# A change to a kernel

A Trainium2 kernel in raw Bass. Each change is traced through the code before it is run; then its result is given, and at the end why.

## The inputs

From the reference program:

~~~python
D_MODEL = 1024
BATCH = 1
SEQ = 512
DEPTH = 2
GRID_W = 64
CTX_LEN = 256
N_MIXERS = 4
Q_BLOCK = 128
ROPE_BASE = 10000.0
EPS = 1e-6
F32 = jnp.float32
MLA_HEADS = 16
MLA_Q_RANK = 384
MLA_KV_RANK = 256
MLA_NOPE = 64
MLA_ROPE = 32
MLA_V = 64
MLA_WIDTH = MLA_HEADS * MLA_V
GLA_HEADS = 4
GLA_DK = D_MODEL // 2
GLA_DV = D_MODEL
GLA_GATE_RANK = 16
GLA_GATE_NORM = 16.0
GLA_CHUNK = 64
GQA_HEADS = 16
GQA_KV_HEADS = 4
GQA_HEAD_DIM = 64
GQA_WIDTH = GQA_HEADS * GQA_HEAD_DIM
SSD_INNER = 2 * D_MODEL
SSD_HEAD_DIM = 64
SSD_HEADS = SSD_INNER // SSD_HEAD_DIM
SSD_GROUPS = 4
SSD_STATE = 128
SSD_CONV = 5
SSD_CHUNK = 64
SSD_XBC = SSD_INNER + 2 * SSD_GROUPS * SSD_STATE
N_EVEN = (DEPTH + 1) // 2
N_ODD = DEPTH // 2
SSM_WIDTH = D_MODEL // 4
SSM_GROUP = 16
SSM_GROUPS = SSM_WIDTH // SSM_GROUP
SSM_STATE = 64
GMLP_WIDTH = D_MODEL - SSM_WIDTH
GMLP_HEAD = 128
GMLP_HEADS = GMLP_WIDTH // GMLP_HEAD
CHUNK = 128
EVEN_IN = SSM_WIDTH + 2 * GMLP_WIDTH
CONV_WIDTH = 3
D_FF = 2816
def setup_inputs(seed=0):
    out = dict(first_inputs(seed))
    for name, value in second_inputs(seed + 1).items():
        if name != "x":
            out[name + "_2"] = value
    return out
def setup_inputs(seed=0):
    import zlib
    import numpy as np
    out = dict(_drawn_inputs(seed))
    spreads = {}
    factors = {'mla_q_norm': 8.0,
     'mla_kv_norm': 8.0,
     'gla_b_gf': 4.978,
     'gla_b_gb': 5.019,
     'gla_o_norm': 3.257,
     's5_b_glu_2': 31.568}
    for name, (base, spread) in spreads.items():
        noise = np.random.default_rng([zlib.crc32(name.encode()), seed]).standard_normal(out[name].shape)
        drawn = base * np.exp(spread * noise) if base else spread * noise
        out[name] = __import__('jax').numpy.asarray(drawn.astype(out[name].dtype))
    for name, factor in factors.items():
        out[name] = (out[name] * factor).astype(out[name].dtype)
    return out
~~~

## The kernel

This version passes the check below. Parts that the changes do not touch are left out, as marked.

~~~python
from contextlib import ExitStack
import numpy as np
import concourse.bass as bass
from concourse import mybir
D, T, TC = 1024, 512, 256
N = T + TC
P = 128
KD = D // P
TX, TCX, TN = T // P, TC // P, N // P
H, NOPE, ROPE, HV = 16, 64, 32, 64
QR, KVR = 384, 256
GH, GK, GV = 4, 128, 256
GATE_NORM = 16.0
LEVELS = [1, 2, 4, 8, 16, 32, 64]
SG = 8
SW = D // 4
GM = 6
# ... lines 18 to 24 left out
BANKS2 = 4
# ... lines 26 to 43 left out
SPLITS += [("mix0", 8), ("gm", 6), ("s5", 2)]
# ... lines 45 to 48 left out
SAT, HAT, _at, _hat = {}, {}, 0, 0
for _n, _w in SPLITS:
    SAT[_n], HAT[_n] = _at, _hat
    _at += _w
    _hat += 0 if _n in LATE else _w
LAT = {n: 8 * i for i, n in enumerate(LATE)}
RESID = ["l0", "l1", "f1", "ev", "f00", "f01", "od", "f10", "f11"]
RAT = {n: 8 * i for i, n in enumerate(RESID)}
PAIRS = H // 2
UNITS = [(2 * p + i, q) for p in range(PAIRS) for q in range(TN) for i in range(2)]
NU = len(UNITS)
def unit_keys(q):
# ... lines 61 to 67 stand in the diff
    return [i for i, at in enumerate(places) if at == l]
class Plan:
    def __init__(self):
        self.index, self.free, self.first, self.count = {}, [], [], []
# ... lines 72 to 84 stand in the diff
                start, weights_n = self.first[self.index[again]], self.count[self.index[again]]
            else:
                weights_n = len(weights)
                for w in weights:
                    if len(self.split) % UT == 0:
                        self.units.append(("split", len(self.split) // UT))
                    self.split.append(w)
            self.first.append(start)
            self.count.append(weights_n)
            for i in range(start, start + weights_n):
                self.last[("split", i // UT)] = len(self.free) - 1
        def ada(layer, j, slots=None):
            for half in range(2):
                self.units.append(("raw", self.ada))
                self.last[("raw", self.ada)] = len(self.free)
                self.ada += 1
            tile(("ada", layer, j), [("arow", 12 * layer + j + 1)], slots=slots)
        def ada_t(layer, j, slots=None):
            tile(("adaT", layer, j), [("mod", 12 * layer + j + 1)], slots=slots)
        def ktiles(name, m, k=KD):
# ... lines 105 to 122 left out
        def queries0(h, slots=None):
            tile(("Q", h), [("q_nope", h + 1), ("q_rope", h + 1)], [("uq", k, h) for k in range(3)], slots=slots)
        def keys0(p, slots=None):
# ... lines 126 to 133 left out
            tile(("S", u), [("p", u + 1)], slots=[u % 2])
# ... lines 135 to 187 left out
        for m in range(8):
            tile(("l1", m), [("resid", RAT["l1"] + m + 1)], ktiles("wout1", m))
        norm("f1")
        norm("mix0")
        for m in range(2):
            tile(("su", m), [("su", m + 1)], ktiles("ein", m))
        for w in range(3):
            for j in SX_AT[w]:
                tile(("sx", j), [("sx", j + 1)])
            wt = [("ein", k, 8 + 2 * w + m) for k in range(KD) for m in range(2)]
# ... lines 198 to 210 stand in the diff
            for f in range(2):
                for j in range(FH):
                    tile(("up", l, f, j), [("conv", 4 * ((2 * l + f) * FH + j + 1))],
                         ktiles(f"up{l}", f * FH + j) + ktiles(f"up{l}", 2 * FH + f * FH + j))
                    if f == j == 0:
                        norm(f"ffn{l}")
                for m in range(8):
                    tile(("dn", l, f, m), [("resid", RAT[f"f{l}{f}"] + m + 1)],
                         [(f"dn{l}", f * FH + k, m) for k in range(FH)])
        ffn(0)
# ... lines 221 to 225 left out
        for m in range(8):
            tile(("od", m), [("resid", RAT["od"] + m + 1)], ktiles("oout", m))
# ... lines 228 to 230 left out
        self.unit_at = {u: i for i, u in enumerate(self.units)}
# ... lines 232 to 240 left out
PLAN = Plan()
class Serial:
    def __init__(self, engine, sem, own):
        self.engine, self.sem, self.own, self.counts = engine, sem, own, {}
    def __call__(self, instruction, name=None):
# ... lines 246 to 251 left out
def build(nc, a):
    fp32, fp22 = mybir.dt.float32, mybir.dt.float32r
    ALU, ACT, AX = mybir.AluOpType, mybir.ActivationFunctionType, mybir.AxisListType
    plan = PLAN
    ctx = ExitStack()
    sems = {}
    def sem(name):
        if name not in sems:
            sems[name] = ctx.enter_context(nc.semaphore("s_" + name))
        return sems[name]
    def sb(name, shape, dt=fp32):
        return ctx.enter_context(nc.sbuf_tensor(name, [P] + shape, dt))
    def place(at, name, shape, dt=fp32):
        scope = ExitStack()
        if at:
            scope.enter_context(nc.sbuf_tensor(f"before_{name}", [P, at], fp32))
        t = scope.enter_context(nc.sbuf_tensor(name, [P] + shape, dt))
        scope.close()
        return t
    with ctx:
# ... lines 272 to 274 left out
        X = sb("X", [KD, T])
# ... lines 276 to 278 left out
        sq = sb("sq", [3, N])
        acc, rstd = sb("acc", [N]), sb("rstd", [N])
# ... lines 281 to 295 left out
        small = place(34816, "small", [3, 8])
        Ahi, Alo = place(20992, "Ahi", [KD, N], fp22), place(27136, "Alo", [KD, N], fp22)
        gR, masks = place(33280, "gR", [N]), place(34048, "masks", [8, P])
        ghi, glo = place(2048, "ghi", [KD, T], fp22), place(6144, "glo", [KD, T], fp22)
        wg = place(10240, "wg", [2, 512])
        gv, S = place(11264, "gv", [TN, GV]), place(12800, "S", [2, 4, GV])
        ex = place(14848, "ex", [2, 2, T])
        gk, bF, nB = (place(16896 + N * i, n, [N]) for i, n in enumerate(["gk", "bF", "nB"]))
        kT = place(19200, "kT", [N])
        gG = place(19968, "gG", [2, T])
        gq, At, Am = (place(T * i, n, [T]) for i, n in enumerate(["gq", "At", "Am"]))
        edge = place(3 * T, "edge", [20])
        Fhi, Flo = place(0, "Fhi", [FH, T], fp22), place(5632, "Flo", [FH, T], fp22)
        cv = place(11264, "cv", [3, 2, T])
        tmp = place(33280, "tmp", [2, 2 * T])
        lB, lC = place(0, "lB", [2, 2, P]), place(512, "lC", [2, SG, 32])
        glw = place(1024, "glw", [2, SW])
        gmw, bs = place(1536, "gmw", [GM, P]), place(2304, "bs", [GM, P])
        U = place(3072, "U", [2, T])
        wS = place(4096, "wS", [TX, 2, SG, P])
        mst = place(12288, "mst", [TX])
# ... lines 317 to 330 stand in the diff
        split_at = []
        @block.sync
        def _(sy):
            ns = {}
            for c, (kind, i) in enumerate(plan.units):
                if c >= RAW:
                    was, j = plan.units[c - RAW]
                    if was == "split":
                        sy.wait_ge(sem("wlo"), j + 1)
                    else:
                        sy.wait_ge(sem("psum"), plan.last[(was, j)] + 1)
                sy.dma_start(raw[:, c % RAW, :], a["units"][c]).then_inc(sem(f"ld{c % RAW}"), 16)
            for k in range(KD):
                sy.wait_ge(sem("out"), k + 1)
                sy.dma_start(a["out"][:, k, :], X[:, k, :]).then_inc(sem("stored"), 16)
            sy.wait_ge(sem("stored"), 16 * KD)
        @block.tensor
        def _(pe):
            at = [0]
            def tile(key):
                n = plan.index[key]
                assert n == at[0], (key, n, at[0])
                at[0] += 1
                if plan.before[n] is not None:
                    for name, value in plan.free[plan.before[n]]:
                        pe.wait_ge(sem(name), value)
                return PS[plan.slot[n]]
            def done(last):
                last.then_inc(sem("psum"), 1)
            seen = [-1]
            def weights(key, i, n=P):
                w = plan.first[plan.index[key]] + i
                s, j = w // UT, w % UT
                if s > seen[0]:
                    pe.wait_ge(sem("wlo"), s + 1)
                    seen[0] = s
                return (x[:, s % CONV, j * P:j * P + n] for x in (whi, wlo))
            def product(out, stat, mov, first, last):
                (sh, sl), (mh, ml) = stat, mov
                nc.tensor.matmul(out, sh, mh, start=first, stop=False)
                nc.tensor.matmul(out, sh, ml, start=False, stop=False)
                return nc.tensor.matmul(out, sl, mh, start=False, stop=last)
            def linear(key, hi, lo, k_at, ready, cols, offset=0, ks=None, col0=0):
                ps = PS[plan.slot[plan.index[key]]]
                ks = ks or list(range(plan.count[plan.index[key]]))
                for i, k in enumerate(ks):
                    if ready is not None:
                        pe.wait_ge(sem("lo"), ready + i)
# ... lines 379 to 438 left out
            pe.wait_ge(sem("lo"), SAT["ckv"] + 2)
# ... lines 440 to 453 left out
                ps = tile(("S", u))
# ... lines 455 to 592 left out
            def s5_in(j):
                ps = tile(("sx", j))
# ... lines 595 to 597 left out
                for i in range(2):
                    last = nc.tensor.matmul(ps[:, i * T:(i + 1) * T], lB[r, j // 4, i, :], U[r, j // 4, :],
                                            start=True, stop=True)
                done(last)
            for m in range(2):
                tile(("su", m))
                done(linear(("su", m), Ahi, Alo, 0, SAT["mix0"] + 1, XO))
            for w in range(3):
                for j in SX_AT[w]:
                    s5_in(j)
                ps = tile(("mv", w))
                for t in range(TX):
                    for k in range(KD):
                        wt = tuple(weights(("mv", w), 2 * k, 2 * P))
                        tok = tuple(x[:, k, t * P:(t + 1) * P] for x in (Ahi, Alo))
                        last = product(ps[:, t * 256:(t + 1) * 256], tok, wt, k == 0, k == KD - 1)
                done(last)
# ... lines 615 to 644 stand in the diff
                for f in range(2):
                    for j in range(FH):
                        tile(("up", l, f, j))
                        for part in range(2):
                            last = linear(("up", l, f, j), *((Ahi, Alo) if l else (Bhi, Blo)), 0, SAT[f"ffn{l}"] + 1, XO, offset=KD * part,
                                          ks=list(range(KD)), col0=T * part)
                        done(last)
                        if f == j == 0:
                            norm(f"ffn{l}")
                    for m in range(8):
                        tile(("dn", l, f, m))
                        done(linear(("dn", l, f, m), Fhi, Flo, 0, SAT[f"act{l}{f}"] + 1, XO))
            ffn(0)
            for m in range(8):
                tile(("ch", m))
                for part in range(2):
                    last = linear(("ch", m), Ahi, Alo, 0, SAT["mix1"] + 1, XO, offset=KD * part,
                                  ks=list(range(KD)), col0=T * part)
                done(last)
# ... lines 664 to 674 left out
        def _(ac):
# ... lines 676 to 680 left out
            ac.dma_start(X[:, :, :], a["xT"]).then_inc(sem("xl"), 16)
            ac.dma_start(CX[:, :, :], a["ctxT"]).then_inc(sem("cl"), 16)
            nc.scalar.preload_act_table_set(LOG_EXP)
            do = Serial(ac, sem, "act")
            converted = [0]
            def convert(n):
                while converted[0] < plan.nsplit:
# ... lines 688 to 697 left out
                    if s >= CONV:
                        ac.wait_ge(sem("psum"), plan.last[("split", s - CONV)] + 1)
                    nc.scalar.activation(whi[:, s % CONV, :], raw[:, c % RAW, :], ACT.Copy).then_inc(sem("whi"), 1)
                    converted[0] += 1
                    split_at.append(n)
            def psum(key):
                n = plan.index[key]
                convert(n - 1)
                ac.wait_ge(sem("psum"), n + 1)
                if key[0] in EAGER:
                    convert(n)
                return PS[plan.slot[n]]
            def act(out, in_, f, bias=None, scale=1.0, sem_name=None, accum=None):
                kw = {} if accum is None else {"accum_out": accum}
                if bias is not None:
                    kw["bias"] = bias
                do(nc.scalar.activation(out, in_, f, scale=scale, **kw), sem_name)
            def squares(name, tiles, waits):
                i = NI[name]
                for k in range(NORMS[i][1]):
# ... lines 718 to 724 left out
                    for src, c0, c1 in tiles(k):
                        act(sq[:, g % 3, c0:c1], src, ACT.Square, sem_name="n_sq")
# ... lines 727 to 736 left out
            def high(dst):
                ac.wait_ge(sem("hf"), split[0] + 1)
                act(dst, hf[:, split[0] % 2, 0:dst.shape[-1]], ACT.Copy, sem_name="hi")
                split[0] += 1
            ac.wait_ge(sem("consts"), 64)
            ac.wait_ge(sem("cz"), 1)
            act(cnd[:, :, 0:2], v_("cond", 0, 16).rearrange("p (k c) -> p k c", c=2), ACT.Silu, sem_name="cnd")
# ... lines 744 to 752 left out
            for m in range(5):
                ps = psum(("c", m))
                act(craw[:, m, :], ps[:, 0:N], ACT.Copy, sem_name="craw")
            squares("cq", lambda k: [(craw[:, k, :], 0, N)], lambda k: [])
            squares("ckv", lambda k: [(craw[:, 3 + k, :], 0, N)], lambda k: [])
            for m in range(8):
                ps = psum(("gate0", m))
                act(gate0[:, m, :], ps[:, 0:N], ACT.Silu, sem_name="gate0")
# ... lines 761 to 770 left out
            ac.dma_start(acc[:, :], a["rope"]).then_inc(sem("rope"), 16)
            psum("kr")
            sc = float(NOPE + ROPE) ** -0.5
            def queries0(h):
                ps = psum(("Q", h))
                r = (slice(0, 64), slice(64, 128))[h % 2]
                act(Q[r, h // 2 % 2, h % 2, :], ps[r, 0:N], ACT.Copy, sem_name="q_nope")
# ... lines 778 to 783 left out
            for t in range(TN):
                ps = psum(("v", t))
                act(V[:, t, :], ps[:, :], ACT.Copy, sem_name="v")
            nc.scalar.preload_act_table_set(LOG_EXP)
            def softmax(u):
                n = P * len(unit_keys(UNITS[u][1]))
                ps = psum(("S", u))
                if u >= 3:
                    ac.wait_ge(sem("psum"), plan.index[("PT", u - 3)] + 1)
# ... lines 793 to 795 left out
            def normalise(u):
                ac.wait_ge(sem("rc"), u + 1)
                n = P * len(unit_keys(UNITS[u][1]))
                act(Pr[:, u % 3, 0:n], Pr[:, u % 3, 0:n], ACT.Copy, None, small[:, 2, u % 8:u % 8 + 1], "pn")
            def pair_high(p):
                ac.wait_ge(sem("og"), TN * p + TN)
                act(Ohi[:, p, :], gate0[:, p, :], ACT.Copy, sem_name="oh")
# ... lines 803 to 828 left out
            act(gR[0:32, :], ps[0:32, 0:N], ACT.Copy, sem_name="gr")
# ... lines 830 to 844 left out
            for h in range(GH):
                ps = psum(("gk", h))
                act(gk[:, :], ps[:, 0:N], ACT.Copy, sem_name="gk")
                for l in range(8):
                    for t in here(GV_AT, l):
                        ps = psum(("gv", h, t))
                        act(gv[:, 2 * t:2 * t + 2, :], ps[:, 0:T].rearrange("p (i v) -> p i v", i=2), ACT.Copy, sem_name="gv")
                    for m in here(GG_AT, l):
                        ps = psum(("gg", h, m))
                        act(gG[:, m, :], ps[:, 0:T], ACT.Copy, sem_name="gg")
# ... lines 855 to 857 left out
                act(edge[:, 10:20], edge[:, 0:10], ACT.Exp, sem_name="kx")
# ... lines 859 to 865 left out
                act(kT[:, :], ps[:, 0:N], ACT.Copy, sem_name="kT")
# ... lines 867 to 869 left out
                act(decayed_kT[1], ps[:, 0:N], ACT.Copy, sem_name="kT")
                act(gG[:, :, :], gG[:, :, :], ACT.Silu, sem_name="gs")
# ... lines 872 to 874 left out
                for m in range(2):
                    ps = psum(("go", h, m))
                    act(ex[:, 1, m, :], ps[:, 0:T], ACT.Copy, sem_name="go")
# ... lines 878 to 886 left out
            for t, n in [(lB, "lB"), (lC, "lC"), (glw, "glw")]:
                ac.dma_start(t[tuple([slice(None)] * len(t.shape))], a[n]).then_inc(sem("s5c"), 16)
            ac.wait_ge(sem("sp_a"), 1)
            act(sp[:, 1, :], v_("log_dt", 0, 8), ACT.Exp, sem_name="sp_b")
            ac.wait_ge(sem("sp_a"), 2)
            act(sp[:, 3, :], sp[:, 2, :], ACT.Exp, sem_name="sp_b")
            ac.wait_ge(sem("sp_a"), 3)
            act(sp[:, 7, :], sp[:, 6, :], ACT.Sin, sem_name="sp_b")
            act(sp[:, 8, :], sp[:, 9, :], ACT.Sin, sem_name="sp_b")
# ... lines 896 to 898 left out
            squares("f1", only, lambda k: [("resid", RAT["l1"] + k + 1)])
            for t, n in [(gmw, "gmw"), (bs, "bs")]:
                ac.dma_start(t[tuple([slice(None)] * len(t.shape))], a[n]).then_inc(sem("evc"), 16)
            root("f1")
            squares("mix0", only, lambda k: [("resid", RAT["f1"] + k + 1)])
            root("mix0")
            for k in range(KD):
                high(Ahi[:, k, 0:T])
            for m in range(2):
                ps = psum(("su", m))
                act(U[:, m, :], ps[:, 0:T], ACT.Copy, sem_name="su")
            for w in range(3):
                for j in SX_AT[w]:
                    psum(("sx", j))
                ps = psum(("mv", w))
                act(mV[:, :, w * 256:(w + 1) * 256], ps[:, :].rearrange("p (t v) -> p t v", t=TX),
                    ACT.Gelu_apprx_tanh, sem_name="mv")
            nc.scalar.preload_act_table_set(LOG_EXP)
            for t in range(TX):
# ... lines 918 to 936 stand in the diff
                i = NI[name]
                def ahead(k):
                    ac.wait_ge(sem("resid"), RAT[before] + k + 1)
                    act(hi[:, k, 0:T], X[:, k, :], ACT.Copy, None, v_(gain, k), "ah")
                    g3 = NK[i] + k - 3
                    j = max(x for x in range(len(NORMS)) if NK[x] <= g3)
# ... lines 943 to 949 stand in the diff
            def ffn(l):
                for f in range(2):
                    for r in range(FH + 2):
                        if r < FH:
                            ps = psum(("up", l, f, r))
                            if f == r == 0:
                                root(f"ffn{l}")
                            j = (2 * l + f) * FH + r
                            if j >= 3:
                                ac.wait_ge(sem("hf"), hf_of(j - 3))
                            ac.wait_ge(sem("scaled"), j + 1)
                            for part in range(2):
                                c = (part * 2 + f) * FH + r
                                act(cv[:, j % 3, part, :], ps[:, part * T:(part + 1) * T], ACT.Identity,
                                    v_(f"ffn_b{l}", c), v_(f"ffn_w{l}", 88 + c), "ca")
                        if 1 <= r <= FH:
                            j = (2 * l + f) * FH + r - 1
                            ac.wait_ge(sem("conv"), 4 * j + 4)
                            act(tmp[:, j % 2, 0:T], cv[:, j % 3, 0, :], ACT.Silu, sem_name="se")
# ... lines 969 to 976 left out
            for r in range(10):
                if r < 8:
# ... lines 979 to 984 left out
                    act(cv[:, r % 3, 0, :], ps[:, 0:T], ACT.Copy, sem_name="oc")
                if 1 <= r <= 8:
                    m = r - 1
                    ac.wait_ge(sem("ch"), m + 1)
                    act(tmp[:, m % 2, 0:T], cv[:, m % 3, 1, :], ACT.Identity, v_("od_b", m), v_("od_w", 16 + m), "oa")
                if r >= 2:
                    high(Fhi[:, r - 2, :])
            feed("ffn1", "ffn_g1", ("od",), "od", Ahi)
            ffn(1)
            for m in range(8):
                psum(("dn", 1, 1, m))
            squares("f2", only, lambda k: [("resid", RAT["f11"] + k + 1)])
            root("f2")
        @block.gpsimd
        def _(po):
            def add(h, l):
# ... lines 1001 to 1020 stand in the diff
                                        ALU.subtract).then_inc(sem("ol"), 1)
            def before_split(n):
                while lowered[0] < PAIRS and n >= plan.index[("PT", 12 * lowered[0] + 16) if lowered[0] < PAIRS - 1 else ("O", PAIRS - 1, TN - 1)]:
# ... lines 1024 to 1037 stand in the diff
                po.wait_ge(sem("whi"), s + 1)
                nc.gpsimd.tensor_tensor(wlo[:, s % CONV, :], raw[:, plan.unit_at[("split", s)] % RAW, :],
                                        whi[:, s % CONV, :].bitcast(fp32), ALU.subtract).then_inc(sem("wlo"), 1)
                if not masked and s * UT >= plan.first[plan.index[("mv", 0)]]:
                    masked = True
                    po.wait_ge(sem("evc"), 16 * 2)
                    nc.gpsimd.affine_select(out=gmw[:, :, :], in_=gmw[:, :, :], compare_op=ALU.is_ge, fill=0.0,
                                            base=0, pattern=[[0, GM], [1, P]], channel_multiplier=-1)\
                        .then_inc(sem("gmw"), 1)
        @block.vector
        def _(ve):
            do = Serial(ve, sem, "dve")
            TTi, TSi, STTi = nc.vector.tensor_tensor, nc.vector.tensor_scalar, nc.vector.scalar_tensor_tensor
            def tt(out, x, y, op, s=None):
                do(TTi(out, x, y, op), s)
            def ts(out, x, s1, s2, op0, op1=None, s=None):
                do(TSi(out, x, s1, s2, op0, op1) if op1 is not None else TSi(out, x, s1, None, op0), s)
            def stt(out, x, sc, y, op0, op1, s=None):
                do(STTi(out, x, sc, y, op0, op1), s)
            def psum(key):
                ve.wait_ge(sem("psum"), plan.index[key] + 1)
                return PS[plan.slot[plan.index[key]]]
            ADD, SUB, MUL, MAX, MIN = ALU.add, ALU.subtract, ALU.mult, ALU.max, ALU.min
            nsq = [0]
            def sums(name):
# ... lines 1063 to 1065 left out
                if i:
                    ve.wait_ge(sem("psum"), plan.index[("ss", NORMS[i - 1][0])] + 1)
                for k in range(1, k_):
                    ve.wait_ge(sem("n_sq"), nsq[0] + per * (k + 1))
# ... lines 1070 to 1074 left out
            def low():
                dst, i = waiting.pop(0)
                hi, lo = dst
                ve.wait_ge(sem("hi"), i + 1)
# ... lines 1079 to 1083 left out
            def queued(hi, lo):
                waiting.append(((hi, lo), made[0]))
                made[0] += 1
            def flush():
                while waiting:
                    low()
            def apply(name, src, gain, hi, lo, n, extra=None):
                i = NI[name]
                ve.wait_ge(sem("n_rs"), 2 * i + 2)
# ... lines 1093 to 1102 left out
            def modulated(name, layer, hi, lo):
                i = NI[name]
                ve.wait_ge(sem("n_rs"), 2 * i + 2)
                for k in range(KD):
                    b = to_split(N)
                    for c, (src, s) in enumerate([(X, slice(0, T)), (CX, slice(T, N))]):
                        tt(b[:, s], src[:, k, :], rstd[:, s], MUL)
                        ts(b[:, s], b[:, s], sc1[:, layer, 2 * k + c:2 * k + c + 1], mod[:, layer, 2 * k + c:2 * k + c + 1],
                           MUL, ADD, s="hf" if c else None)
# ... lines 1112 to 1125 left out
            ve.wait_ge(sem("consts"), 64)
# ... lines 1127 to 1134 left out
            ve.wait_ge(sem("craw"), 5)
# ... lines 1136 to 1144 left out
            ve.wait_ge(sem("rope"), 16)
# ... lines 1146 to 1164 left out
            def inverse(u):
                ve.wait_ge(sem("p"), u + 1)
                do(nc.vector.reciprocal(small[:, 2, u % 8:u % 8 + 1], small[:, 1, u % 8:u % 8 + 1]), "rc")
            def out(p, q):
                ps = psum(("O", p, q))
                g = gate0[:, p, q * P:(q + 1) * P]
                ve.wait_ge(sem("gate0"), p + 1)
# ... lines 1172 to 1179 left out
            for u in range(NU):
# ... lines 1181 to 1189 left out
                ps = psum(("PT", u))
                do(nc.vector.tensor_copy(PT[:, i, 0:n], ps[:, 0:n]), ("pta", "ptb")[i])
                if i:
                    if q in (1, 3) and p + 1 < PAIRS:
                        q_rope(2 * p + 2 + q // 2)
                    if q == 2 and p + 1 < PAIRS:
                        k_odd(p + 1)
                    if q in (0, 4):
                        ada(*more[2 * p + q // 4])
                    if q in (2, 5):
# ... lines 1200 to 1209 stand in the diff
                resid(("l0", m), m, mod[:, 0, 32 + 2 * m:33 + 2 * m])
                ps = psum(("l0", m))
                stt(CX[:, m, :], ps[:, T:N], mod[:, 0, 33 + 2 * m:34 + 2 * m], CX[:, m, :], MUL, ADD, "residc")
            sums("n1")
            modulated("n1", 1, Ahi, Alo)
            def decay(h, d):
                ps = psum((("gf", "gb")[d], h))
                b = (bF, nB)[d]
                ve.wait_ge(sem("g_log"), 6 * h + 3 * d + 1)
                ts(b[:, :], ps[:, 0:N], v_(("b_gf", "b_gb")[d], h), 0.0, ADD, MIN, s="g_min")
                ve.wait_ge(sem("g_log"), 6 * h + 3 * d + 3)
                tt(b[:, :], b[:, :], ex[:, d, :, :].rearrange("p a t -> p (a t)")[:, 0:N], SUB)
                pre = ex[:, 0, :, :].rearrange("p a t -> p (a t)")
                for c in range(5):
                    s = slice(c * P, (c + 1) * P) if c < 4 else slice(T, N)
                    w = s.stop - s.start
                    if d == 0:
                        do(nc.vector.tensor_tensor_scan(b[:, s], ones[:, 0:w], b[:, s], 0.0, MUL, ADD))
                    else:
                        do(nc.vector.tensor_tensor_scan(pre[:, s], ones[:, 0:w], b[:, s], 0.0, MUL, ADD))
# ... lines 1230 to 1232 left out
            for h in range(GH):
                ve.wait_ge(sem("kx"), 11 * h) if h else None
# ... lines 1235 to 1251 left out
                def masked(l):
# ... lines 1253 to 1256 left out
                    if l and h + l > 1:
                        ve.wait_ge(sem("ladd"), 7 * h + l - 1)
                    tt(dst, src, m, MUL, "lev")
                ve.wait_ge(sem("glc"), 32)
                exponents(1)
                masked(0)
                ve.wait_ge(sem("gk"), h + 1)
                for l in range(1, 8):
# ... lines 1265 to 1268 left out
                    ve.wait_ge(sem("lx"), 7 * h + l)
# ... lines 1270 to 1274 left out
                for d in range(2):
                    ve.wait_ge(sem("kx"), 11 * h + 6 + 5 * d)
                    e = ex[:, d, :, :].rearrange("p a t -> p (a t)")
                    tt(e[:, 0:N], e[:, 0:N], gk[:, :], MUL, "kd")
                for j in range(2):
                    ve.wait_ge(sem("qx"), 2 * h + j + 1)
# ... lines 1281 to 1297 left out
                ve.wait_ge(sem("gs"), h + 1)
# ... lines 1299 to 1304 left out
            ve.wait_ge(sem("s5c"), 16 * 3)
            lr, li = col(0), v_("lam_im", 0, 8)
            ts(lr, v_("lam_re", 0, 8), -1e-4, None, MIN, s="sp_a")
            ve.wait_ge(sem("sp_b"), 1)
# ... lines 1309 to 1323 left out
            ve.wait_ge(sem("sp_b"), 4)
# ... lines 1325 to 1350 left out
            do(nc.vector.tensor_copy(lC[:, 0, :, :], t0), "lZ")
# ... lines 1352 to 1356 left out
            for b in LEVELS:
                shape = [P, SG, b]
                cm, sm = (tab[:, i, :, b - 1:b].to_broadcast(shape) for i in range(2))
                cs, sn = (tab[:, i, :, 0:b] for i in range(2))
                t0, t1 = (tmp[:, 0, i * 512:i * 512 + SG * b].rearrange("p (g o) -> p g o", g=SG) for i in range(2))
                tt(t0, cs, cm, MUL)
                tt(t1, sn, sm, MUL)
                tt(tab[:, 0, :, b:2 * b], t0, t1, SUB)
                tt(t0, cs, sm, MUL)
                tt(t1, sn, cm, MUL)
                tt(tab[:, 1, :, b:2 * b], t0, t1, ADD, "tab")
            for m in range(6, 8):
                resid(("l1", m), m, mod[:, 1, 32 + 2 * m:33 + 2 * m])
            do(nc.vector.tensor_copy(step.rearrange("p (g t) -> p g t", g=SG), sp[:, 3, :].rearrange("p (g o) -> p g o", o=1).to_broadcast([P, SG, P])))
            do(nc.vector.memset(step.rearrange("p (g t) -> p g t", g=SG)[:, :, 0], 0.0))
            sums("f1")
            ve.wait_ge(sem("n_rs"), 2 * NI["f1"] + 2)
            for k in range(KD):
                stt(X[:, k, :], X[:, k, :], v_("final_g", k), rstd[:, 0:T], MUL, MUL, "resid")
            ts(small2[:, 0:1], eps1[:, 0:1], 1.0, None, MUL, s="n_use")
# ... lines 1377 to 1407 stand in the diff
                    tt(col(26), gr, ct, MUL)
                    tt(col(27), gi, st_, MUL)
                    tt(col(24), col(26), col(27), SUB)
                    tt(col(26), gi, ct, MUL)
                    tt(col(27), gr, st_, MUL)
                    tt(col(25), col(26), col(27), ADD)
                    for i in range(2):
# ... lines 1415 to 1437 stand in the diff
            flush()
            def feed(name, gain, end, hi, lo):
                i = NI[name]
                ve.wait_ge(sem("psum"), plan.index[("ss", NORMS[i - 1][0])] + 1)
                def ahead(k):
                    ve.wait_ge(sem("ah"), LAT[name] + k + 1)
                    stt(lo[:, k, 0:T], X[:, k, :], v_(gain, k), hi[:, k, 0:T].bitcast(fp32), MUL, SUB, "lo")
                    if k:
                        ve.wait_ge(sem("n_sq"), nsq[0] + k + 1)
                        g = NK[i] + k
# ... lines 1448 to 1454 stand in the diff
                nsq[0] += 8
            def used():
                ts(small2[:, 0:1], eps1[:, 0:1], 1.0, None, MUL, s="n_use")
            def scaled(ps, name):
                r2 = rstd[:, 0:T].rearrange("p (o t) -> p o t", o=1).to_broadcast([P, 2, T])
                both = ps[:, :].rearrange("p (o t) -> p o t", o=2)
                tt(both, both, r2, MUL, name)
            def ffn(l):
                for f in range(2):
                    for r_ in range(FH + 1):
                        if r_ < FH:
                            ps = psum(("up", l, f, r_))
                            j = (2 * l + f) * FH + r_
                            if f == r_ == 0:
                                ve.wait_ge(sem("n_rs"), 2 * NI[f"ffn{l}"] + 2)
# ... lines 1470 to 1472 left out
                            for part in range(2):
                                ve.wait_ge(sem("ca"), 2 * j + part + 1)
# ... lines 1475 to 1479 left out
                        if r_:
                            j = (2 * l + f) * FH + r_ - 1
                            ve.wait_ge(sem("se"), j + 1)
# ... lines 1483 to 1493 left out
            for r_ in range(9):
                if r_ < 8:
                    ps = psum(("ch", r_))
                    if r_ == 0:
                        ve.wait_ge(sem("n_rs"), 2 * NI["mix1"] + 2)
                    scaled(ps, "squared")
                    ve.wait_ge(sem("oc"), r_ + 1)
                    tt(cv[:, r_ % 3, 1, :], cv[:, r_ % 3, 0, :], ps[:, T:2 * T], MUL, "ch")
                if r_:
# ... lines 1503 to 1505 left out
                    ve.wait_ge(sem("oa"), m + 1)
# ... lines 1507 to 1519 left out
            ve.wait_ge(sem("n_rs"), 2 * NI["f2"] + 2)
# ... lines 1521 to 1548 left out
def _arrays(w):
# ... lines 1550 to 1595 left out
    lB, lC = np.zeros((P, 2, 2, P), np.float32), np.zeros((P, 2, SG, 32), np.float32)
    for j in range(SG):
        for g in range(2):
            for r, (b, c) in enumerate([("s5_b_re_2", "s5_c_re_2"), ("s5_b_im_2", "s5_c_im_2")]):
                at = 32 * (j % 4) + 16 * g
# ... lines 1601 to 1625 left out
~~~

## The check

Each version is built for the chip and then run in the instruction-level simulator with its race detector on. The run must end, and the outputs must be finite and agree with the reference within bounds. A version can fail by a data race, a semaphore race, a deadlock, NaN or inf, wrong values, a read of memory that it has not written, or a refusal by the build. The simulator fills memory that was never written with NaN and refuses most reads of bytes that still belong to an earlier tile. The race detector takes semaphore waits and drains, with what follows from them, as order. Queue order serves between TensorE's matmuls and transposes, except in the row-tile case below; on another engine it does not order a compute instruction's write after an earlier compute instruction's read, whatever the distance. It also counts as data races, when nothing orders them, two engines on one PSUM bank and 32-partition quadrant, reads included; two matmuls from different row tiles of one tiling mode into one bank and quadrant; and two Pool instructions in which different Q7 cores both read or both write the same 16 partitions, the cores being counted from each operand's start partition. A wait on an engine's compute instruction covers its earlier compute instructions. Most reads of SBUF or PSUM bytes last written under another tensor's name are refused, padding included.

## Change 1, to the kernel above

~~~diff
--- before.py
+++ after.py
@@ -61,7 +61,7 @@
     return list(range(TN)) if q < TX else list(range(TX, TN))
 LOG_EXP = "natural_log_exp_and_others"
 GV_AT, GG_AT = [0, 1, 2], [3, 4]
-BACK = 5
+TURN = [4, 5, 6, 7, 0, 1, 2, 3]
 SX_AT = [[0, 1, 2], [3, 4, 5], [6, 7]]
 EV_K = [2, 3, 4, 5, 6, 7, 0, 1]
 def here(places, l):
@@ -72,13 +72,17 @@
         self.split, self.units, self.ada = [], [], 0
         self.last = {}
         self.slot, self.before, self.in_slot, self.turn = [], [], {}, 0
-        def tile(key, free, weights=(), again=None, slots=None):
+        def tile(key, free, weights=(), again=None, slots=None, beside=None):
             self.index[key] = n = len(self.free)
             self.free.append(free)
-            slot = (slots or range(BANKS2))[self.turn % len(slots or range(BANKS2))]
-            self.turn += 1
+            if beside is None:
+                slot = (slots or range(BANKS2))[self.turn % len(slots or range(BANKS2))]
+                self.turn += 1
+                self.before.append(self.in_slot.get(slot))
+            else:
+                slot = self.slot[self.index[beside]]
+                self.before.append(None)
             self.slot.append(slot)
-            self.before.append(self.in_slot.get(slot))
             self.in_slot[slot] = n
             start = len(self.split)
             if again is not None:
@@ -198,13 +202,18 @@
             tile(("mv", w), [("mv", w + 1)], wt)
         for m in range(GM):
             tile(("mu", m), [("mu", m + 1)], ktiles("ein", 2 + m))
-        for m in range(GM):
-            tile(("mg", m), [("mg", m + 1)])
-        for c in range(2):
-            tile(("sy", c), [("sy", c + 1)])
+        for i in range(GM // 2):
+            tile(("mg", i), [("mg", 2 * i + 2)])
+        for c in (1, 0):
+            tile(("sy", c), [("sy", 2 - c)])
+        rows = lambda i, ks: [("eout", k, m) for k in ks for m in (2 * i, 2 * i + 1)]
+        for i in range(2):
+            tile(("eva", i), [], rows(i, EV_K[:2]))
         for c in range(2):
             tile(("glu", c), [("glu", c + 1)])
-        for m in range(8):
+        for i in range(2):
+            tile(("evb", i), [("resid", RAT["ev"] + 2 * i + 2)], rows(i, EV_K[2:]), beside=("eva", i))
+        for m in range(4, 8):
             tile(("ev", m), [("resid", RAT["ev"] + m + 1)],
                  [("eout", k, m) for k in EV_K])
         def ffn(l):
@@ -317,14 +326,20 @@
         mV, mU = place(12544, "mV", [TX, GM * P]), place(15616, "mU", [GM, T])
         tab = place(18688, "tab", [2, SG, P])
         sp = place(20736, "sp", [32, SG])
-        spare = place(20992, "spare", [KD, 2 * P])
+        back_at = [place(23040, "back0", [2, T]), place(24064, "back1", [2, T]), place(20992, "back2", [2, T]),
+                   place(22016, "back3", [2, T])]
         Ehi, Elo = place(25088, "Ehi", [KD, T], fp22), place(29184, "Elo", [KD, T], fp22)
         Bhi, Blo = place(14336, "Bhi", [KD, T], fp22), place(18432, "Blo", [KD, T], fp22)
         step = tmp[:, 0, :]
+        nC = tmp[:, 1, 768:1024].rearrange("p (g o) -> p g o", o=32)
         level_ex = [ex[:, 0, :, :], ex[:, 1, :, :],
                     sq[:, :, :].rearrange("p a t -> p (a t)")[:, 0:2 * T].rearrange("p (i t) -> p i t", i=2)]
         decayed_kT = [kT[:, :], sq[:, 0, :]]
-        wtmp = sq[:, :, :].rearrange("p a t -> p (a t)")[:, 0:2 * T]
+        sq_row = sq[:, :, :].rearrange("p a t -> p (a t)")
+        wtmp = sq_row[:, 0:2 * T]
+        turned = [(b[:, 0, :], b[:, 1, :]) for b in back_at]
+        turned += [(sq_row[:, 0:T], sq_row[:, T:2 * T]), (sq_row[:, 2 * T:3 * T], sq_row[:, 3 * T:4 * T]),
+                   (tmp[:, 0, 0:T], tmp[:, 0, T:2 * T]), (acc[:, 0:T], rstd[:, 0:T])]
         def v_(name, i=0, n=1):
             return vec[:, VAT[name][0] + i:VAT[name][0] + i + n]
         block = ctx.enter_context(nc.Block())
@@ -615,30 +630,47 @@
             for m in range(GM):
                 tile(("mu", m))
                 done(linear(("mu", m), Ahi, Alo, 0, None, XO))
-            for m in range(GM):
-                ps = tile(("mg", m))
+            for i in range(GM // 2):
+                ps = tile(("mg", i))
                 pe.wait_ge(sem("mvn"), TX)
                 pe.wait_ge(sem("gmw"), 1)
-                for t in range(TX):
-                    last = nc.tensor.matmul(ps[:, t * P:(t + 1) * P], mV[:, t, m * P:(m + 1) * P], gmw[:, m, :],
-                                            start=True, stop=True)
+                for m in (2 * i, 2 * i + 1):
+                    for t in range(TX):
+                        o = (m - 2 * i) * T + t * P
+                        last = nc.tensor.matmul(ps[:, o:o + P], mV[:, t, m * P:(m + 1) * P], gmw[:, m, :],
+                                                start=True, stop=True)
                 done(last)
-            for c in range(2):
+            for c in (1, 0):
                 ps = tile(("sy", c))
-                pe.wait_ge(sem("lZ"), 2)
+                pe.wait_ge(sem("lZ"), 3)
                 for j in range(4 * c, 4 * c + 4):
-                    pe.wait_ge(sem("sh" if j < BACK else "shp"), j + 1 if j < BACK else j + 1 - BACK)
+                    pe.wait_ge(sem("sh"), TURN.index(j) + 1)
                     r = slice(32 * (j % 4), 32 * (j % 4) + 32)
-                    for i in range(2):
-                        last = nc.tensor.matmul(ps[r, 0:T], lC[:, i, j, :], wS[:, :, i, j, :], start=i == 0, stop=i == 1)
+                    rs, is_ = turned[j]
+                    nc.tensor.matmul(ps[r, 0:T], lC[:, 0, j, :], wS[:, :, 0, j, :], start=True, stop=False)
+                    nc.tensor.matmul(ps[r, 0:T], lC[:, 1, j, :], rs, start=False, stop=False)
+                    nc.tensor.matmul(ps[r, 0:T], nC[:, j, :], is_, start=False, stop=False)
+                    last = nc.tensor.matmul(ps[r, 0:T], lC[:, 1, j, :], wS[:, :, 1, j, :], start=False, stop=True)
                 done(last)
+            def ev_rows(key, i, ks):
+                ps = tile((key, i))
+                for n, k in enumerate(ks):
+                    pe.wait_ge(sem("lo"), SAT["gm"] + EV_K.index(k) + 1)
+                    for half in range(2):
+                        last = product(ps[:, half * T:(half + 1) * T], tuple(weights((key, i), 2 * n + half)),
+                                       (Ehi[:, k, :], Elo[:, k, :]), k == EV_K[0], k == EV_K[-1])
+                done(last)
+            for i in range(2):
+                ev_rows("eva", i, EV_K[:2])
             for c in range(2):
                 ps = tile(("glu", c))
                 pe.wait_ge(sem("y2"), 2)
                 for k in range(2):
                     last = nc.tensor.matmul(ps[:, 0:T], glw[:, k, c * P:(c + 1) * P], U[:, k, :], start=k == 0, stop=k == 1)
                 done(last)
-            for m in range(8):
+            for i in range(2):
+                ev_rows("evb", i, EV_K[2:])
+            for m in range(4, 8):
                 tile(("ev", m))
                 done(linear(("ev", m), Ehi, Elo, 0, SAT["gm"] + 1, XO, ks=EV_K))
             def ffn(l):
@@ -918,19 +950,26 @@
                 act(hf[:, 0, 0:GM * P], mV[:, t, :], ACT.Square, None, 1.0, "mv_ss", mst[:, t:t + 1])
             act(mst[:, :], mst[:, :], ACT.Ln, eps1[:, 0:1], 1.0 / (GM * P), "mv_ss")
             act(mst[:, :], mst[:, :], ACT.Exp, None, -0.5, "mv_rs")
+            for t in range(TX):
+                act(mV[:, t, :], mV[:, t, :], ACT.Copy, None, mst[:, t:t + 1], "mvn")
             for m in range(GM):
                 ps = psum(("mu", m))
                 act(mU[:, m, :], ps[:, 0:T], ACT.Gelu_apprx_tanh, sem_name="mu")
-            for m in range(GM):
-                psum(("mg", m))
+            for i in range(GM // 2):
+                psum(("mg", i))
+            for m in range(2):
+                high(Ehi[:, 2 + m, :])
+            for c in (1, 0):
+                psum(("sy", c))
+                ac.wait_ge(sem("sy"), 2 - c)
+                act(U[:, c, :], U[:, c, :], ACT.Gelu_apprx_tanh, sem_name="y2")
+            for m in range(2, 4):
                 high(Ehi[:, 2 + m, :])
             for c in range(2):
-                psum(("sy", c))
-                ac.wait_ge(sem("sy"), c + 1)
-                act(U[:, c, :], U[:, c, :], ACT.Gelu_apprx_tanh, sem_name="y2")
-            for c in range(2):
                 ps = psum(("glu", c))
-                act(tmp[:, 1, c * T:(c + 1) * T], ps[:, 0:T], ACT.Sigmoid, v_("b_glu", c), 1.0, "glu")
+                act(tmp[:, 0, c * T:(c + 1) * T], ps[:, 0:T], ACT.Sigmoid, v_("b_glu", c), 1.0, "glu")
+            for m in range(4, GM):
+                high(Ehi[:, 2 + m, :])
             for c in range(2):
                 high(Ehi[:, c, :])
             def feed(name, gain, end, before, hi):
@@ -943,7 +982,7 @@
                     ac.wait_ge(sem("n_acc"), NA[j] + max(1, g3 - NK[j]))
                     act(sq[:, (g3 + 3) % 3, 0:T], X[:, k, :], ACT.Square, sem_name="n_sq")
                 for m in range(8):
-                    psum((*end, m))
+                    psum(("evb", m // 2) if end[0] == "ev" and m < 4 else (*end, m))
                     if m:
                         ahead(m - 1)
                 ahead(7)
@@ -1001,20 +1040,6 @@
                 po.wait_ge(sem("lev"), 8 * h + l + 1)
                 nc.gpsimd.tensor_tensor(At[:, :], At[:, :], Am[:, :], ALU.add).then_inc(sem("ladd"), 1)
                 po.wait_ge(sem("ladd"), 7 * h + l)
-            def turn_back(j):
-                po.wait_ge(sem("scan"), 1)
-                po.wait_ge(sem("psum"), plan.index[("mu", GM - 1)] + 1)
-                cs, sn = (tab[:, i, j:j + 1, :].to_broadcast([P, TX, P]) for i in range(2))
-                re, im = (wS[:, :, i, j, :] for i in range(2))
-                rc, ic, rs, is_ = (spare[:, i:i + TX, c:c + P] for i in (0, TX) for c in (0, P))
-                for out, x, y, op in [(rc, re, cs, ALU.mult), (rs, re, sn, ALU.mult), (ic, im, cs, ALU.mult),
-                                      (is_, im, sn, ALU.mult), (re, rc, is_, ALU.subtract), (im, ic, rs, ALU.add)]:
-                    last = nc.gpsimd.tensor_tensor(out, x, y, op)
-                    if out is not im:
-                        turned[0] += 1
-                        last.then_inc(sem("turn"), 1)
-                        po.wait_ge(sem("turn"), turned[0])
-                last.then_inc(sem("shp"), 1)
             def pair_low(p):
                 po.wait_ge(sem("oh"), p + 1)
                 nc.gpsimd.tensor_tensor(Olo[:, p, :], gate0[:, p, :], Ohi[:, p, :].bitcast(fp32),
@@ -1024,14 +1049,9 @@
                     pair_low(lowered[0])
                     lowered[0] += 1
             lowered = [0]
-            turned = [0]
             sums = [(plan.index[("lev", h, l)], h, l) for h in range(GH) for l in range(1, 8)]
-            masked = back = False
+            masked = False
             for s in range(plan.nsplit):
-                if not back and split_at[s] > plan.index[("mg", 1)]:
-                    back = True
-                    for j in range(BACK, SG):
-                        turn_back(j)
                 before_split(split_at[s])
                 while sums and sums[0][0] < split_at[s]:
                     add(*sums.pop(0)[1:])
@@ -1200,10 +1220,10 @@
                         ada_t(*more[2 * p + q // 4])
             out(PAIRS - 1, TN - 1)
             scales(1)
-            def resid(key, m, gate=None, n_sem="resid"):
+            def resid(key, m, gate=None, n_sem="resid", at=0):
                 ps = psum(key)
                 if gate is None:
-                    tt(X[:, m, :], ps[:, 0:T], X[:, m, :], ADD, n_sem)
+                    tt(X[:, m, :], ps[:, at:at + T], X[:, m, :], ADD, n_sem)
                 else:
                     stt(X[:, m, :], ps[:, 0:T], gate, X[:, m, :], MUL, ADD, n_sem)
             for m in range(8):
@@ -1377,31 +1397,30 @@
             sums("mix0")
             apply("mix0", lambda k: X[:, k, :], lambda k: v_("mix_g0", k), lambda k: Ahi[:, k, 0:T],
                   lambda k: Alo[:, k, 0:T], T)
-            def rotate(x, j, back):
+            def rotate(x, j):
                 a_, b_ = (y.rearrange("p (i c t) -> p i c t", i=2, t=P) for y in (tmp[:, 1, :], wtmp))
+                re, im = wS[:, :, 0, j, :], wS[:, :, 1, j, :]
+                cs, sn = (tab[:, i, j:j + 1, :].to_broadcast([P, 2 * TX, P]) for i in range(2))
+                flat = lambda y: y.rearrange("p i c t -> p (i c) t")
+                tt(flat(a_), x.rearrange("p (c t) -> p c t", t=P), cs, MUL)
+                tt(flat(b_), x.rearrange("p (c t) -> p c t", t=P), sn, MUL, "sx")
+                tt(re, a_[:, 0], b_[:, 1], ADD)
+                tt(im, a_[:, 1], b_[:, 0], SUB)
+            def turn_back(j):
                 cs, sn = (tab[:, i, j:j + 1, :].to_broadcast([P, TX, P]) for i in range(2))
                 re, im = wS[:, :, 0, j, :], wS[:, :, 1, j, :]
-                if back:
-                    for i, y in enumerate((re, im)):
-                        tt(a_[:, i], y, cs, MUL)
-                        tt(b_[:, i], y, sn, MUL)
-                else:
-                    cs, sn = (tab[:, i, j:j + 1, :].to_broadcast([P, 2 * TX, P]) for i in range(2))
-                    flat = lambda y: y.rearrange("p i c t -> p (i c) t")
-                    tt(flat(a_), x.rearrange("p (c t) -> p c t", t=P), cs, MUL)
-                    tt(flat(b_), x.rearrange("p (c t) -> p c t", t=P), sn, MUL, "sx")
-                tt(re, a_[:, 0], b_[:, 1], SUB if back else ADD)
-                tt(im, a_[:, 1], b_[:, 0], ADD if back else SUB, "sh" if back else None)
+                rs, is_ = (y.rearrange("p (c t) -> p c t", t=P) for y in turned[j])
+                tt(rs, re, sn, MUL)
+                tt(is_, im, sn, MUL)
+                tt(re, re, cs, MUL)
+                tt(im, im, cs, MUL, "sh")
             for j in range(SG):
-                rotate(psum(("sx", j))[:, :], j, False)
+                rotate(psum(("sx", j))[:, :], j)
+            ts(nC, lC[:, 0, :, :], -1.0, None, MUL, s="lZ")
             for c in range(TX):
                 for i in range(2):
                     x = wS[:, c, i, :, :].rearrange("p g t -> p (g t)")
-                    do(nc.vector.tensor_tensor_scan(x, step, x, 0.0, MUL, ADD), "scan" if c == TX - 1 and i else None)
-                if c == 1:
-                    ve.wait_ge(sem("mv_rs"), 1)
-                    for t in range(TX):
-                        ts(mV[:, t, :], mV[:, t, :], mst[:, t:t + 1], None, MUL, s="mvn")
+                    do(nc.vector.tensor_tensor_scan(x, step, x, 0.0, MUL, ADD))
                 if c < TX - 1:
                     gr, gi = (wS[:, c, i, :, P - 1] for i in range(2))
                     ct, st_ = (tab[:, i, :, P - 1] for i in range(2))
@@ -1415,23 +1434,32 @@
                         first = wS[:, c + 1, i, :, 0]
                         tt(col(26), col(24 + i), col(3), MUL)
                         tt(first, first, col(26), ADD)
-            for j in range(BACK):
-                rotate(None, j, True)
-            for m in range(GM):
-                ps = psum(("mg", m))
+            for j in TURN:
+                if j == 0:
+                    psum(("mu", GM - 1))
+                turn_back(j)
+            def gate_row(m):
+                ps = psum(("mg", m // 2))
                 v4 = lambda y: y.rearrange("p (c t) -> p c t", c=4)
-                stt(v4(tmp[:, 1, 0:T]), v4(ps[:, 0:T]), v_("v_g", m), bs[:, m:m + 1, :].to_broadcast([P, 4, P]), MUL, ADD, "mg")
+                o = m % 2 * T
+                stt(v4(tmp[:, 1, 0:T]), v4(ps[:, o:o + T]), v_("v_g", m), bs[:, m:m + 1, :].to_broadcast([P, 4, P]),
+                    MUL, ADD, "mg")
                 ve.wait_ge(sem("mu"), m + 1)
                 b = to_split(T)
                 tt(b, tmp[:, 1, 0:T], mU[:, m, :], MUL, "hf")
                 queued(Ehi[:, 2 + m, :], Elo[:, 2 + m, :])
+            for m in range(2):
+                gate_row(m)
+            flush()
+            for c in (1, 0):
+                ps = psum(("sy", c))
+                stt(U[:, c, :], U[:, c, :], v_("s5_d", c), ps[:, 0:T], MUL, ADD, "sy")
+            for m in range(2, GM):
+                gate_row(m)
             flush()
             for c in range(2):
-                ps = psum(("sy", c))
-                stt(U[:, c, :], U[:, c, :], v_("s5_d", c), ps[:, 0:T], MUL, ADD, "sy")
-            for c in range(2):
                 ve.wait_ge(sem("glu"), c + 1)
-                e = tmp[:, 1, c * T:(c + 1) * T]
+                e = tmp[:, 0, c * T:(c + 1) * T]
                 b = to_split(T)
                 tt(b, e, U[:, c, :], MUL, "hf")
                 queued(Ehi[:, c, :], Elo[:, c, :])
@@ -1448,7 +1476,10 @@
                         first = sq[:, (g - 1) % 3, 0:T] if k == 1 else acc[:, 0:T]
                         tt(acc[:, 0:T], first, sq[:, g % 3, 0:T], ADD, "n_acc")
                 for m in range(8):
-                    resid((*end, m), m)
+                    if end[0] == "ev" and m < 4:
+                        resid(("evb", m // 2), m, at=m % 2 * T)
+                    else:
+                        resid((*end, m), m)
                     if m:
                         ahead(m - 1)
                 ahead(7)
~~~

### Trace

1. The hunks, in order.
   - `BACK` gives way to `TURN = [4,5,6,7,0,1,2,3]`.
   - `Plan.tile` gains `beside`, which reuses a slot without a turn.
   - The plan pairs `mg` rows, reverses `sy`, and splits ev rows 0–3 into `eva`/`evb` around `glu`.
   - `spare` becomes `back0..3`; `nC` and `turned` are new.
   - PE: paired `mg`, four-matmul `sy`, `ev_rows`.
   - ACT: `mvn` moves here from Vector; the `high`, `sy` and `glu` order changes; `glu` writes `tmp[:, 0]`.
   - Pool loses `turn_back`.
   - Vector gains `turn_back`, `nC`, `gate_row`, and `resid(at=)`.

2. Slots. `BANKS2 = 4`. Let mg0 take s. Then mg1 s+1, mg2 s+2, sy1 s+3, sy0 s, eva0 s+1, eva1 s+2, glu0 s+3, glu1 s. The `evb` tiles reuse s+1 and s+2 without a turn, then ev4 takes s+1 and ev5 s+2. Does a tile land on an open partial sum? Only glu0 and glu1 come between, on s+3 and s. `in_slot[slot] = n` is set to `evb`, so ev4 waits on `resid` RAT+2 and ev5 on RAT+4, which are the second `resid` of each pair. The empty free list of `eva` is never waited on.

3. Accumulation. `product(..., k == EV_K[0], k == EV_K[-1])` starts at k=2 in `eva` and stops at k=1 in `evb`. The halves 0:512 and 512:1024 are separate 2 KiB banks, so each bank holds one group; the Trainium skill's PSUM page says `first_mm` clears only the bank it writes. No other start touches those banks in between. Weight order `for k in ks for m in (2i, 2i+1)` matches the index `2*n + half`. The `lo` waits use `EV_K.index(k)+1`; gate rows supply 1..6 (k=2..7) and glu rows 7, 8 (k=0, 1). These agree.

4. `sy` algebra. The old form was lC0·(re·cs − im·sn) + lC1·(im·cs + re·sn). The new matmuls give lC0·(re·cs), lC1·rs with rs = re·sn, nC·is_ with nC = −lC0 and is_ = im·sn, and lC1·(im·cs). `turn_back` computes rs and is_ before overwriting re and im. The expressions are equal. Each `ps[r, 0:T]` group starts once and stops once in its own quadrant.

5. `nC` is `tmp[:, 1, 768:1024]`, 8 × 32 = 256 values. `rotate` uses all of `tmp[:, 1, :]`, but `ts(nC, ...)` follows the last rotate. `gate_row` writes only 0:512 of that row. The `lZ` wait rises from 2 to 3, and one increment is added. The earlier second increment stands in left-out lines, and the old wait of 2 relied on it. PE waits before reading, and the bytes were written under `tmp`.

6. `turned` buffers.
   - j=4 and 5: sq columns 0:2048 of 3·768 = 2304. `wtmp` readers are Vector's own, before.
   - j=6: `tmp[:, 0, :]`, which is `step`; the scans are all over by then.
   - j=7: acc and rstd. `apply("mix0")` waited on `n_rs`, which follows the sum matmul that reads acc.
   - j=0..3: back0 23040–24064, back1 24064–25088, back2 20992–22016, back3 22016–23040. All lie inside Ahi (20992–27136).

   Is Ahi still being read? Before j=0, `psum(("mu", GM - 1))` waits for the last matmul that reads Ahi. The first four trips do not touch that region. Ehi begins at 25088 and sp ends at 20992, so neither overlaps.

7. `sh` values. Order 4,5,6,7,0,1,2,3 increments 1..8. PE c=1 waits 1..4 and c=0 waits 5..8. The `scan`, `shp` and `turn` waits go away with the Pool code that used them.

8. Later overwriters of turned data. ACT writes `tmp[:, 0]` in `glu` after `psum(("glu", c))`, and PE issues glu after both `sy` tiles. Feed writes sq, acc, and Blo (18432–22528, over back2 and part of back3) only after `evb`, which PE completes later still. mU is read by Vector before the `resid` that ACT awaits ahead of Bhi. Each path has an explicit wait.

9. `mvn` on ACT. `act(mV, mV, ACT.Copy, None, mst[:, t:t+1], "mvn")` makes four increments, and PE waits for TX = 4. mst comes from the preceding `mv_rs` on the same `Serial`, whose body is left out; the Exp over mst relies on the same serialisation. Removing Vector's `mv_rs` wait raises a question: may `to_split` write hf[:, 0] while ACT still uses it for squares? `gate_row(0)` first waits for mg0, and PE issued mg0 after `mvn` 4, which covers those squares. The gap is closed.

10. Deadlock walk.
   - PE reaches mg0..2 after mvn and gmw, then sy1 after sh 4. sy0 needs `mg` ≥ 2.
   - Vector does rows 0 and 1; its flush needs two `high`, which ACT issues right after the mg waits. Both sides proceed.
   - Vector does sy for c=1 then c=0; ACT waits `2 - c` = 1, then 2. y2 reaches 2.
   - eva0 needs `mg` ≥ 4 and eva1 needs `mg` ≥ 6. Row 5's `stt` comes after row 4's split, which at most needs the `hi` of row 2 or 3; ACT issues those two highs before `psum(("glu", 0))`.
   - glu0 needs sy ≥ 1 and glu1 sy ≥ 2, both met. ACT then does the sigmoids and highs 4 and 5, so Vector's flush ends and it meets the `glu` waits.
   - evb needs `lo` up to SAT+8, supplied by Vector after highs 0 and 1. No circle appears.

11. Weight conversion. Could `convert(n - 1)` at glu0 wait on eva1 before eva1 has its weights? Conversion is in unit order, and eva1's units come before any unit whose buffer eva1 frees. Tiles of 12 weights are smaller than the 16 of `mv` and `up`. The stop condition sits in left-out lines, so this rests on the printed buffer wait `plan.last[("split", s - CONV)] + 1`.

12. `mg` reads and banks. Offsets `o = (m - 2i)*T + t*P` run 0..384 and 512..896, and `gate_row` reads `m % 2 * T`. Freeing at 2i+2 covers both rows. `resid(at=m % 2 * T)` agrees with evb halves. ACT's feed waits on `evb` m//2 as Vector's does. Vector reads one PSUM tensor per op. The cross-engine PSUM reads follow the tile's `psum` count, and slot reuse follows the free counts, so no bank is shared at once.

13. Weighing. The riskiest new access is Vector writing `back0..3` over Ahi; `psum(("mu", GM - 1))` closes it. The next is the hf reuse, closed through mvn and mg. The remaining doubt lies in left-out lines around `convert`, and in any unseen use of the old keys. The forecast is that the version passes.

Verdict before the run: it passes the check (chance of passing: 85 in 100).

### Result

The version passed the check. It also gave the right result on a Trainium2 chip.

## Why change 1 passed

A near version failed with a data race:

~~~text
RaceCondition: Single-core race (core 0)
WRITE(tmp) without proper synchronization with prior op READ(tmp) which is DVE instruction #1175, but this WRITE is only synchronized with DVE instructions through #1173.
Prior Instruction I-20067 : DVE TensorTensor wait:S[s_lo]>=41 out=[dt.float32@hf_set:[[1536, 128], [1, 512]]] in=[dt.float32@tmp_set+1024:[[2048, 128], [1, 512]], dt.float32@mU_set+2560:[[3072, 128], [1, 512]]] op=AluOpType.mult  update:S[s_hf]++1
[cut]
~~~

From that version to this one:

~~~diff
--- before.py
+++ after.py
@@ -968,5 +968,5 @@
             for c in range(2):
                 ps = psum(("glu", c))
-                act(tmp[:, 1, c * T:(c + 1) * T], ps[:, 0:T], ACT.Sigmoid, v_("b_glu", c), 1.0, "glu")
+                act(tmp[:, 0, c * T:(c + 1) * T], ps[:, 0:T], ACT.Sigmoid, v_("b_glu", c), 1.0, "glu")
             for m in range(4, GM):
                 high(Ehi[:, 2 + m, :])
@@ -1460,5 +1460,5 @@
             for c in range(2):
                 ve.wait_ge(sem("glu"), c + 1)
-                e = tmp[:, 1, c * T:(c + 1) * T]
+                e = tmp[:, 0, c * T:(c + 1) * T]
                 b = to_split(T)
                 tt(b, e, U[:, c, :], MUL, "hf")
~~~

The easiest place to break was the buffer that receives the `glu` sigmoid. `act(tmp[:, 0, c * T:(c + 1) * T], ps[:, 0:T], ACT.Sigmoid, ...)` follows `psum(("glu", c))`. The earlier users of `tmp[:, 0]` that matter are `turn_back(6)` on Vector and the `sy` matmuls for c=1, j=6. PE issues both `sy` tiles before `glu`, after waiting on `sh`, so the `psum` count orders them before the sigmoid.

The near version wrote `tmp[:, 1]`. The message names the earlier read: `tmp_set+1024` is `tmp[:, 1]`, and `mU_set+2560` is 5 × 512, hence m=5. It is the multiply `tt(b, tmp[:, 1, 0:T], mU[:, m, :], MUL, "hf")` of `gate_row(5)`, DVE instruction #1175. The message does not print the writer; it is likely the c=0 sigmoid, since c=1 writes the other half.

That sigmoid knows Vector only through #1173. This is likely row 5's `stt`, whose `mg` count of 6 frees the slot of `eva` 1, ahead of `glu` on PE. The multiply comes after it. Vector's `glu` wait orders the sigmoid before the later read, not after this one. The rule, that a write must be ordered after the earlier read, comes from the message and the check. The near version on a chip: not run.

The trace in hindsight. Step 8 decided it: "PE issues glu after both `sy` tiles" is what orders the sigmoid's write to `tmp[:, 0]` after that row's earlier users. Step 10 holds the other half, that `eva` 1 needs `mg` at 6, but the trace did not set the `glu` buffer against `gate_row`'s reads of `tmp[:, 1]`. Step 13 named the Ahi overlay as riskiest; that closure also holds. 

Step 5 rested on a left-out second `lZ` increment, step 9 on the left-out body of `Serial`, and step 11 on the left-out stop condition of `convert`. The simulator pass settles these doubts for the simulated run; the right result on a chip is a separate observation and does not prove the ordering.

To carry over. When an engine's result is put into a scratch row that another engine also uses, find the last read of that row and check that the writer's wait chain covers that read itself, not only the instruction whose count frees the PSUM slot before it.
